# Reload of the saved residual stream before the first output projection: DMA grouping, completion semaphores, and the DVE residual loop

A Trainium2 kernel in raw Bass, reviewed for correctness before it was run.

## The reference

~~~python
import jax, jax.numpy as jnp
from jax import lax
import numpy as np
D_MODEL = 1024
BATCH = 1
SEQ = 1024
DEPTH = 2
DEC_BATCH = 8
DEC_SEQ = 1
PAST_LEN = 4096
PAGE_SIZE = 128
N_EVEN = (DEPTH + 1) // 2
N_ODD = DEPTH // 2
N_MOD = 6
EPS = 1e-6
NEG = -1e30
CONV_CH = D_MODEL // 2
CONV_W = 3
HG_WIDTH = D_MODEL // 2
HG_DK = 128
HG_HEADS = HG_WIDTH // HG_DK
HG_CHUNK = 64
EVEN_SPLITS = (CONV_CH, 2 * CONV_CH, 3 * CONV_CH, 3 * CONV_CH + HG_WIDTH,
               3 * CONV_CH + 2 * HG_WIDTH, 3 * CONV_CH + 3 * HG_WIDTH)
EVEN_IN = 3 * CONV_CH + 4 * HG_WIDTH
EVEN_OUT = CONV_CH + HG_WIDTH
MLA_HEADS = 8
NOPE = 128
ROPE_D = 64
V_D = 128
Q_LORA = 384
KV_LORA = 256
ROPE_THETA = 10000.0
MLA_SCALE = (NOPE + ROPE_D) ** -0.5
Q_BLOCK = 128
D_FF = ((8 * D_MODEL // 3 + 255) // 256) * 256
kernel_name = 'hybrid_conv_hgrn2_mla_adaln_decode_step'
F32 = jnp.float32
def rmsnorm(x, g):
    xf = x.astype(F32)
    y = xf * lax.rsqrt(jnp.mean(xf * xf, axis=-1, keepdims=True) + EPS)
    return (y * g.astype(F32)).astype(x.dtype)
def adaln_mod(c, w, b):
    m = jax.nn.silu(c) @ w + b
    return [t[:, None, :] for t in jnp.split(m, N_MOD, axis=-1)]
def modulate(x, g, shift, scale):
    return rmsnorm(x, g) * (1 + scale) + shift
def rope(x, pos):
    half = ROPE_D // 2
    inv = ROPE_THETA ** (-jnp.arange(half, dtype=F32) / half)
    ang = pos.astype(F32)[:, None] * inv[None, :]
    cos = jnp.cos(ang)[None, :, None, :]
    sin = jnp.sin(ang)[None, :, None, :]
    x1 = x[..., :half].astype(F32)
    x2 = x[..., half:].astype(F32)
    return jnp.concatenate([x1 * cos - x2 * sin, x1 * sin + x2 * cos], axis=-1).astype(x.dtype)
def short_conv(u, buf, w):
    T = u.shape[1]
    p = jnp.concatenate([buf.astype(u.dtype), u], axis=1)
    y = w[0] * p[:, 0:T]
    for j in range(1, CONV_W):
        y = y + w[j] * p[:, j:j + T]
    return y, p[:, -(CONV_W - 1):]
def hgrn_gates(q_pre, f_pre, lb):
    N, T, _ = q_pre.shape
    fp = f_pre.astype(F32)
    sig = jax.nn.sigmoid(fp)
    logf = jnp.log(lb + (1 - lb) * sig)
    k = (1 - lb) * jax.nn.sigmoid(-fp)
    q = jax.nn.silu(q_pre.astype(F32)) * (HG_DK ** -0.5)
    shp = (N, T, HG_HEADS, HG_DK)
    return q.reshape(shp), k.reshape(shp), logf.reshape(shp)
def hgrn_chunked(q, k, v, logf):
    N, T, H, K = q.shape
    n = T // HG_CHUNK
    def chunks(a):
        return a.reshape(N, n, HG_CHUNK, H, a.shape[-1]).transpose(1, 0, 3, 2, 4)
    causal = jnp.tril(jnp.ones((HG_CHUNK, HG_CHUNK), bool))[:, :, None]
    def step(S, inp):
        qc, kc, vc, gc = inp
        G = jnp.cumsum(gc, axis=2)
        o = jnp.einsum('nhtk,nhkv->nhtv', qc * jnp.exp(G), S)
        decay = jnp.exp(jnp.where(causal, G[:, :, :, None] - G[:, :, None], NEG))
        A = jnp.einsum('nhtk,nhsk,nhtsk->nhts', qc, kc, decay)
        o = o + jnp.einsum('nhts,nhsv->nhtv', A, vc)
        GL = G[:, :, -1:]
        S = jnp.exp(GL[:, :, 0])[..., None] * S + jnp.einsum('nhsk,nhsv->nhkv', kc * jnp.exp(GL - G), vc)
        return S, o
    S0 = jnp.zeros((N, H, K, v.shape[-1]), F32)
    S, o = lax.scan(step, S0, (chunks(q), chunks(k), chunks(v), chunks(logf)))
    o = o.transpose(1, 0, 3, 2, 4).reshape(N, T, H, v.shape[-1])
    return o, S
def hgrn_recurrent(q, k, v, logf, S0):
    def step(S, inp):
        qt, kt, vt, gt = inp
        S = jnp.exp(gt)[..., None] * S + kt[..., None] * vt[..., None, :]
        return S, jnp.einsum('nhk,nhkv->nhv', qt, S)
    tm = lambda a: jnp.moveaxis(a, 1, 0)
    S, o = lax.scan(step, S0.astype(F32), (tm(q), tm(k), tm(v), tm(logf)))
    return jnp.moveaxis(o, 0, 1), S
def even_mixer(h, conv_buf, S0, w_in, conv_w, lb, gnorm, w_out):
    N, T, _ = h.shape
    z = h @ w_in
    bg, cg, xv, qp, fp, ip, gp = jnp.split(z, EVEN_SPLITS, axis=-1)
    conv_y, new_buf = short_conv(cg * xv, conv_buf, conv_w)
    a_out = bg * conv_y
    q, k, logf = hgrn_gates(qp, fp, lb)
    v = ip.astype(F32).reshape(N, T, HG_HEADS, HG_DK)
    if S0 is None:
        o, S = hgrn_chunked(q, k, v, logf)
    else:
        o, S = hgrn_recurrent(q, k, v, logf, S0)
    o = rmsnorm(o, gnorm) * jax.nn.silu(gp.astype(F32).reshape(N, T, HG_HEADS, HG_DK))
    b_out = o.reshape(N, T, HG_WIDTH).astype(h.dtype)
    y = jnp.concatenate([a_out, b_out], axis=-1) @ w_out
    return y, new_buf, S
def mla_project(h, pos, w_dqkv, q_norm, w_uq, kv_norm, w_uk):
    N, T, _ = h.shape
    d = h @ w_dqkv
    cq = rmsnorm(d[..., :Q_LORA], q_norm)
    ckv = rmsnorm(d[..., Q_LORA:Q_LORA + KV_LORA], kv_norm)
    kr = rope(d[..., Q_LORA + KV_LORA:][:, :, None], pos)[:, :, 0]
    q = (cq @ w_uq).reshape(N, T, MLA_HEADS, NOPE + ROPE_D)
    q_lat = jnp.einsum('nthd,chd->nthc', q[..., :NOPE], w_uk)
    q_rope = rope(q[..., NOPE:], pos)
    return q_lat, q_rope, ckv, kr
def latent_scores(q_lat, q_rope, ckv, kr):
    s = jnp.einsum('nthc,nsc->nhts', q_lat, ckv) + jnp.einsum('nthr,nsr->nhts', q_rope, kr)
    return s.astype(F32) * MLA_SCALE
def mla_out(ctx, w_uv, w_o):
    N, T = ctx.shape[:2]
    o = jnp.einsum('nthc,chv->nthv', ctx, w_uv)
    return o.reshape(N, T, MLA_HEADS * V_D) @ w_o
def mla_prompt_attend(q_lat, q_rope, ckv, kr):
    T = q_lat.shape[1]
    outs = []
    for i in range(T // Q_BLOCK):
        lo, hi = i * Q_BLOCK, (i + 1) * Q_BLOCK
        s = latent_scores(q_lat[:, lo:hi], q_rope[:, lo:hi], ckv[:, :hi], kr[:, :hi])
        mask = jnp.arange(hi)[None, :] <= jnp.arange(lo, hi)[:, None]
        p = jax.nn.softmax(jnp.where(mask, s, NEG), axis=-1).astype(ckv.dtype)
        outs.append(jnp.einsum('nhts,nsc->nthc', p, ckv[:, :hi]))
    return jnp.concatenate(outs, axis=1)
def mla_sample_attend(q_lat, q_rope, ckv_new, kr_new, ckv_past, kr_past):
    T = q_lat.shape[1]
    P = ckv_past.shape[1]
    s_past = latent_scores(q_lat, q_rope, ckv_past, kr_past)
    s_new = latent_scores(q_lat, q_rope, ckv_new, kr_new)
    s_new = jnp.where(jnp.tril(jnp.ones((T, T), bool)), s_new, NEG)
    p = jax.nn.softmax(jnp.concatenate([s_past, s_new], axis=-1), axis=-1).astype(ckv_new.dtype)
    return (jnp.einsum('nhts,nsc->nthc', p[..., :P], ckv_past)
            + jnp.einsum('nhts,nsc->nthc', p[..., P:], ckv_new))
def swiglu(h, w_gu, w_down):
    g, u = jnp.split(h @ w_gu, 2, axis=-1)
    return (jax.nn.silu(g) * u) @ w_down
def setup_inputs(seed: int = 0) -> dict:
    key = jax.random.key(seed)
    ks = iter(jax.random.split(key, 40))
    nrm = lambda shape, scale: jax.random.normal(next(ks), shape, F32) * scale
    D = D_MODEL
    n_pages = PAST_LEN // PAGE_SIZE
    n_used = DEC_BATCH * n_pages
    n_phys = n_used + (n_used + 3) // 4
    page_table = jax.random.permutation(next(ks), n_phys)[:n_used].reshape(DEC_BATCH, n_pages).astype(jnp.int32)
    return {
        'x_prompt': nrm((BATCH, SEQ, D), 1.0),
        'x_sample': nrm((DEC_BATCH, DEC_SEQ, D), 1.0),
        'c_prompt': nrm((BATCH, D), 1.0),
        'c_sample': nrm((DEC_BATCH, D), 1.0),
        'cache_conv': nrm((N_EVEN, DEC_BATCH, CONV_W - 1, CONV_CH), 1.0),
        'state_hgrn': nrm((N_EVEN, DEC_BATCH, HG_HEADS, HG_DK, HG_DK), 0.5),
        'cache_ckv': nrm((N_ODD, n_phys, PAGE_SIZE, KV_LORA), 1.0),
        'cache_krope': nrm((N_ODD, n_phys, PAGE_SIZE, ROPE_D), 1.0),
        'page_table': page_table,
        'w_ada': nrm((DEPTH, D, N_MOD * D), 0.5 * D ** -0.5),
        'b_ada': nrm((DEPTH, N_MOD * D), 0.01),
        'norm_mix': 1.0 + nrm((DEPTH, D), 0.02),
        'norm_ffn': 1.0 + nrm((DEPTH, D), 0.02),
        'w_in_even': nrm((N_EVEN, D, EVEN_IN), D ** -0.5),
        'conv_w': nrm((N_EVEN, CONV_W, CONV_CH), CONV_W ** -0.5),
        'hg_lb_logits': nrm((N_EVEN, HG_WIDTH), 0.5),
        'hg_gnorm': 1.0 + nrm((N_EVEN, HG_DK), 0.02),
        'w_out_even': nrm((N_EVEN, EVEN_OUT, D), EVEN_OUT ** -0.5),
        'w_dqkv': nrm((N_ODD, D, Q_LORA + KV_LORA + ROPE_D), D ** -0.5),
        'q_norm': 1.0 + nrm((N_ODD, Q_LORA), 0.02),
        'w_uq': nrm((N_ODD, Q_LORA, MLA_HEADS * (NOPE + ROPE_D)), Q_LORA ** -0.5),
        'kv_norm': 1.0 + nrm((N_ODD, KV_LORA), 0.02),
        'w_uk': nrm((N_ODD, KV_LORA, MLA_HEADS, NOPE), KV_LORA ** -0.5),
        'w_uv': nrm((N_ODD, KV_LORA, MLA_HEADS, V_D), KV_LORA ** -0.5),
        'w_o': nrm((N_ODD, MLA_HEADS * V_D, D), (MLA_HEADS * V_D) ** -0.5),
        'w_gu': nrm((DEPTH, D, 2 * D_FF), D ** -0.5),
        'w_down': nrm((DEPTH, D_FF, D), D_FF ** -0.5),
        'norm_final': 1.0 + nrm((D,), 0.02),
    }
def reference(x_prompt, x_sample, c_prompt, c_sample, cache_conv, state_hgrn, cache_ckv, cache_krope,
              page_table, w_ada, b_ada, norm_mix, norm_ffn, w_in_even, conv_w, hg_lb_logits, hg_gnorm,
              w_out_even, w_dqkv, q_norm, w_uq, kv_norm, w_uk, w_uv, w_o, w_gu, w_down, norm_final):
    Bp, Tp, _ = x_prompt.shape
    Bs, Ts, _ = x_sample.shape
    past_len = page_table.shape[1] * PAGE_SIZE
    pos_p = jnp.arange(Tp)
    pos_s = past_len + jnp.arange(Ts)
    lb_sm = jax.nn.softmax(hg_lb_logits.astype(F32), axis=0)
    lb_all = jnp.concatenate([jnp.zeros_like(lb_sm[:1]), jnp.cumsum(lb_sm, axis=0)[:-1]], axis=0)
    xp, xs = x_prompt, x_sample
    conv_p, hg_p, ckv_p, kr_p = [], [], [], []
    conv_s, hg_s, ckv_s, kr_s = [], [], [], []
    for l in range(DEPTH):
        j = l // 2
        mp = adaln_mod(c_prompt, w_ada[l], b_ada[l])
        ms = adaln_mod(c_sample, w_ada[l], b_ada[l])
        hp = modulate(xp, norm_mix[l], mp[0], mp[1])
        hs = modulate(xs, norm_mix[l], ms[0], ms[1])
        if l % 2 == 0:
            zero_buf = jnp.zeros((Bp, CONV_W - 1, CONV_CH), hp.dtype)
            yp, bp_, Sp = even_mixer(hp, zero_buf, None, w_in_even[j], conv_w[j], lb_all[j],
                                     hg_gnorm[j], w_out_even[j])
            ys, bs_, Ss = even_mixer(hs, cache_conv[j], state_hgrn[j], w_in_even[j], conv_w[j],
                                     lb_all[j], hg_gnorm[j], w_out_even[j])
            conv_p.append(bp_)
            hg_p.append(Sp)
            conv_s.append(bs_)
            hg_s.append(Ss)
        else:
            qlp, qrp, ckvp, krp = mla_project(hp, pos_p, w_dqkv[j], q_norm[j], w_uq[j], kv_norm[j], w_uk[j])
            yp = mla_out(mla_prompt_attend(qlp, qrp, ckvp, krp), w_uv[j], w_o[j])
            qls, qrs, ckvs, krs = mla_project(hs, pos_s, w_dqkv[j], q_norm[j], w_uq[j], kv_norm[j], w_uk[j])
            ckv_past = cache_ckv[j, page_table].reshape(Bs, past_len, KV_LORA)
            kr_past = cache_krope[j, page_table].reshape(Bs, past_len, ROPE_D)
            ys = mla_out(mla_sample_attend(qls, qrs, ckvs, krs, ckv_past, kr_past), w_uv[j], w_o[j])
            ckv_p.append(ckvp)
            kr_p.append(krp)
            ckv_s.append(ckvs)
            kr_s.append(krs)
        xp = xp + mp[2] * yp
        xs = xs + ms[2] * ys
        hp = modulate(xp, norm_ffn[l], mp[3], mp[4])
        hs = modulate(xs, norm_ffn[l], ms[3], ms[4])
        xp = xp + mp[5] * swiglu(hp, w_gu[l], w_down[l])
        xs = xs + ms[5] * swiglu(hs, w_gu[l], w_down[l])
    y_prompt = rmsnorm(xp, norm_final)
    y_sample = rmsnorm(xs, norm_final)
    return (y_prompt, y_sample, jnp.stack(conv_p), jnp.stack(hg_p), jnp.stack(ckv_p), jnp.stack(kr_p),
            jnp.stack(conv_s), jnp.stack(hg_s), jnp.stack(ckv_s), jnp.stack(kr_s))
_drawn_inputs = setup_inputs
def setup_inputs(seed=0):
    import zlib
    import numpy as np
    out = dict(_drawn_inputs(seed))
    spreads = {}
    factors = {'cache_ckv': 7.556,
     'cache_krope': 8.0,
     'b_ada': 2.752,
     'norm_ffn': 7.129,
     'hg_gnorm': 8.0,
     'q_norm': 8.0,
     'kv_norm': 8.29,
     'norm_final': 9.668}
    for name, (base, spread) in spreads.items():
        noise = np.random.default_rng([zlib.crc32(name.encode()), seed]).standard_normal(out[name].shape)
        drawn = base * np.exp(spread * noise) if base else spread * noise
        out[name] = __import__('jax').numpy.asarray(drawn.astype(out[name].dtype))
    for name, factor in factors.items():
        out[name] = (out[name] * factor).astype(out[name].dtype)
    return out
~~~

## The kernel before

This version failed with a semaphore race:

~~~text
SemaphoreRace: DVE (I-32771) waits for semaphore $143 x_back >= 16, which can be met by SP (I-326) (incremented it to 16) and also by SP (I-338) (incremented it to 112): on hardware the wait may pass after either.
~~~

Parts that the change does not touch are left out, as marked.

~~~python
from contextlib import ExitStack
import concourse.bass as bass
import numpy as np
from concourse import mybir
F = mybir.dt.float32
R = mybir.dt.float32r
I32 = mybir.dt.int32
ACT = mybir.ActivationFunctionType
ALU = mybir.AluOpType
AX = mybir.AxisListType
RMAX = bass.bass_isa.ReduceOp.max
P = 128
D = 1024
KT = D // P
T = 1024
NS = 8
N = T + NS
NC = 3
CW = N // NC
LASTP = CW - NS
TB = T // P
EPS = 1e-6
CG = 4
GC = P // CG
NEG = -1e30
HEADS = 4
CH = 64
NCH = T // CH
BL = 8
NBL = T // BL
CB = CH // BL
FF = 2816
FT = FF // P
FFN_CHUNKS = [(0, 6), (6, 6), (12, 5), (17, 5)]
MH = 8
ROPE = 64
HR = ROPE // 2
CT = 2
QT = 3
MLA_SCALE = (P + ROPE) ** -0.5
PAGES = 32
ST = 8
STEPS = TB
PW = CT * P + ROPE
O0 = QT + CT
PIECES = [(d, h * NBL // 2, NBL // 2) for d in range(4) for h in range(2)] + [(d, 0, NBL) for d in range(4, BL)]
AW = 256
ADA_SHIFT_SCALE = 2 * KT // 2
ADA_MIX = 3 * KT // 2
ADA_LAYER = 6 * KT // 2
G_IN = 0
G_OUT = G_IN + 7 * HEADS
G_FFN0 = G_OUT + KT
FFN_SLOTS = 2 * FT + KT * len(FFN_CHUNKS)
G_LAT = G_FFN0 + FFN_SLOTS
G_PAIR = G_LAT + 6
PAIR_SLOTS = 6 + KT
PAIRS = MH // 2
G_FFN1 = G_PAIR + PAIRS * PAIR_SLOTS
G_END = G_FFN1 + FFN_SLOTS
Z_ORDER = [4, 3, 5, 1, 2, 0, 6]
SLOT_F, SLOT_Q, SLOT_V, SLOT_CG, SLOT_XV, SLOT_BG, SLOT_G = range(7)
READY0 = (0, 0, 2)
BC = (9, 8)
WK = 9
ROWS0 = KT - 1
NORMS = [KT, KT, KT, QT, CT, KT, KT]
SQ_BASE = [NC * sum(NORMS[:i]) for i in range(len(NORMS) + 1)]
ADD_BASE = [NC * sum(n - 1 for n in NORMS[:i]) for i in range(len(NORMS) + 1)]
SS_BANKS = {0: (7, 3, 7), 1: (7, 3, 7), 2: (7, 3, 5), 3: (7, 5, 6), 4: (3, 4, 7), 5: (7, 3, 5), 6: (7, 3, 5)}
SS_AFTER = {(0, 2): KT, (1, 2): 3 * KT + KT, (4, 2): 9 * KT + QT}
SAMPLE_NORM = {0: 0, 1: 1, 2: 2, 5: 3}
HI_MIX, HI_OUT, HI_FFN0, HI_LAT, HI_CQ, HI_CKV, HI_FFN1 = (NC * n for n in (0, KT, 2 * KT, 3 * KT, 4 * KT, 4 * KT + QT, 4 * KT + QT + CT))
def row_tiles(g):
    if g >= G_FFN1:
        return row_tiles(g - G_FFN1 + G_FFN0) if g < G_END else KT
    if g >= G_PAIR:
        u = (g - G_PAIR) % PAIR_SLOTS
        return QT if u < 3 else CT if u < 5 else 2 * CT if u == 5 else 2
    if G_FFN0 <= g < G_LAT:
        g -= G_FFN0
        for _, n in FFN_CHUNKS:
            if g < 2 * n:
                return KT
            g -= 2 * n
            if g < KT:
                return n
            g -= KT
    return KT
FILLS = []
for _d in range(STEPS):
    FILLS += [("ropes", _d), ("keys", _d, 0)] + ([("probs", _d - 1)] if _d > 0 else []) + [("keys", _d, f) for f in (1, 2, 3)]
FILLS += [("probs", STEPS - 1), ("peaks",), ("weights",), ("sums",)]
FILL = {key: i for i, key in enumerate(FILLS)}
NF = len(FILLS)
def unit(u):
    d, small = divmod(u, 2)
    return (d % 2, d // 2, True) if small else (d % 2, TB - 1 - d // 2, False)
class InOrder:
    def __init__(self, eng, sem):
        self.eng, self.sem, self.base, self.n = eng, sem, 0, 0
    def put(self, ins):
        ins.then_inc(self.sem, 1)
        self.n += 1
    def wait(self):
        self.eng.wait_ge(self.sem, self.base + self.n if not isinstance(self.base, int) else self.base + self.n)
    def __call__(self, ins):
        self.put(ins)
        self.wait()
    def enter(self, i, per):
        self.start, self.per = self.base + self.n, per
        self.base, self.n = i * per + self.start, 0
    def leave(self, turns):
        assert self.n == self.per, (self.n, self.per)
        self.base, self.n = self.start + turns * self.per, 0
def cols(c):
    return slice(c * CW, (c + 1) * CW)
def one(ap):
    return ap.rearrange("p o n -> p (o n)")
def trunk(nc, x_prompt, x_sample, c_prompt, c_sample, cache_conv, state_hgrn, cache_ckv, cache_krope,
          page_table, w_ada, b_ada, norm_mix, norm_ffn, w_in_even, conv_w, hg_gnorm, w_out_even, w_dqkv,
          q_norm, w_uq, kv_norm, w_uk, w_uv, w_o, w_gu, w_down, norm_final, rope_cos, rope_sin,
          y_prompt, y_sample, conv_prompt, hgrn_prompt, ckv_prompt, krope_prompt,
          conv_sample, hgrn_sample, ckv_sample, krope_sample):
    ctx = ExitStack()
    with ctx:
        def sb(name, shape, dt=F):
            return ctx.enter_context(nc.sbuf_tensor(name, shape, dt))
        def sem(name):
            return ctx.enter_context(nc.semaphore(name))
        xT = sb("xT", [P, KT, N])
        hh = sb("hh", [P, KT, N], R)
        hl = sb("hl", [P, KT, N], R)
        w_at = nc.sbuf_base
        wst = [sb(f"wst{b}", [P, KT, P]) for b in range(2)]
        whi = [sb(f"whi{b}", [P, KT, P], R) for b in range(2)]
        wlo = [sb(f"wlo{b}", [P, KT, P], R) for b in range(2)]
        ident = sb("ident", [P, P])
        ones = sb("ones", [P, P])
        vec0 = sb("vec0", [P, P])
# ... lines 141 to 154 left out
        ARENA = 75648
# ... lines 156 to 201 left out
        NH = 6
# ... lines 203 to 283 left out
        UQ = MH * (P + ROPE)
# ... lines 285 to 291 left out
        wuvw = lay("tail", "wuvw", [P, CT, MH * P])
        own = lay("tail", "own", [P, D])
        ytok = [lay("fin", f"ytok{b}", [P, D]) for b in range(2)]
        x_rest = nc.dram_tensor("x_rest", [P, KT, N], F).ap()
        crow = lay("fin", "crow", [72, P])
        low = [ctx.enter_context(nc.psum_tensor(f"bank{i}", [P, 512], F)) for i in range(NC)]
        w34 = ctx.enter_context(nc.psum_tensor("bank34", [P, 1024], F))
        w56 = ctx.enter_context(nc.psum_tensor("bank56", [P, 1024], F))
        b7 = ctx.enter_context(nc.psum_tensor("bank7", [P, 512], F))
        bank = [t[:] for t in low] + [w[:, 512 * j:512 * j + 512] for w in (w34, w56) for j in range(2)] + [b7[:]]
        sbank = [w34, w56]
        vecs_loaded, x_loaded, ident_ready = map(sem, ("vecs_loaded", "x_loaded", "ident_ready"))
        vec_bank, vec_ready, xt_bank, xt_act, xt_dve = map(sem, ("vec_bank", "vec_ready", "xt_bank", "xt_act", "xt_dve"))
        ada_part = sem("ada_part")
        siluc_ready, ada_used, ada_copied, ada_back, ada_bank, mod_ready = map(
            sem, ("siluc_ready", "ada_used", "ada_copied", "ada_back", "ada_bank", "mod_ready"))
        ada_loaded = [sem(f"ada_loaded{b}") for b in range(2)]
        w_loaded = [sem(f"w_loaded{b}") for b in range(2)]
        w_hi, w_split = sem("w_hi"), sem("w_split")
        bank_ready = [sem(f"bank_ready{c}") for c in range(NC)]
        bank_free = [sem(f"bank_free{c}") for c in range(NC)]
        sq_ready, acc_ready, ss_ready, rt_ready, rs_ready, ht_ready = map(
            sem, ("sq_ready", "acc_ready", "ss_ready", "rt_ready", "rs_ready", "ht_ready"))
        us_ready, ush_ready, ls_ready = map(sem, ("us_ready", "ush_ready", "ls_ready"))
        hi_ready, lo_ready = sem("hi_ready"), sem("lo_ready")
        dve_order, x_order, pool_order = sem("dve_order"), sem("x_order"), sem("pool_order")
        turns = sem("turns")
        x_saved, x_back = sem("x_saved"), sem("x_back")
        qsig_ready, gsig_ready = sem("qsig_ready"), sem("gsig_ready")
        ki_ready, ki_used, qe_ready, e_ready = map(sem, ("ki_ready", "ki_used", "qe_ready", "e_ready"))
        a_ready, a_taken, wk_half, wk_ready, wk_free = map(sem, ("a_ready", "a_taken", "wk_half", "wk_ready", "wk_free"))
        bc_ready = [sem(f"bc_ready{b}") for b in range(2)]
        bc_free = [sem(f"bc_free{b}") for b in range(2)]
        st_ready, o_ready, o_taken, dv_ready, s_new = map(sem, ("st_ready", "o_ready", "o_taken", "dv_ready", "s_new"))
        oacc_ready, hsq_ready, hrt_ready, y_ready = map(sem, ("oacc_ready", "hsq_ready", "hrt_ready", "y_ready"))
        s0_loaded, st_saved, so_saved = sem("s0_loaded"), sem("st_saved"), sem("so_saved")
        act_ready, ahi_ready, alo_ready = map(sem, ("act_ready", "ahi_ready", "alo_ready"))
        rope_loaded, sw_ready, kr_ready, kr2_ready, cqs_ready = map(
            sem, ("rope_loaded", "sw_ready", "kr_ready", "kr2_ready", "cqs_ready"))
        tk_ready, tk_taken = sem("tk_ready"), sem("tk_taken")
        tk_saved = [sem(f"tk_saved{b}") for b in range(4)]
        wuq_loaded, wuk_loaded, wuv_loaded, ptab_loaded, wow_loaded = map(
            sem, ("wuq_loaded", "wuk_loaded", "wuv_loaded", "ptab_loaded", "wow_loaded"))
        qs_ready, qs_sw, qs_taken, wt_ready, wt_taken, ql_ready = map(
            sem, ("qs_ready", "qs_sw", "qs_taken", "wt_ready", "wt_taken", "ql_ready"))
        page_in = [sem(f"page_in{q}") for q in range(4)]
        rope_in = [sem(f"rope_in{q}") for q in range(4)]
        fill_ready, fill_out, q_ready, ds_ready, dn_ready, dp_ready, pv_ready, da_ready, dw_ready, lm_ready = map(
            sem, ("fill_ready", "fill_out", "q_ready", "ds_ready", "dn_ready", "dp_ready", "pv_ready", "da_ready", "dw_ready", "lm_ready"))
        os_ready, os_taken, own_part, own_taken, xs_bank, xs_ready = map(
            sem, ("os_ready", "os_taken", "own_part", "own_taken", "xs_bank", "xs_ready"))
        masks_ready, newmask_ready, knew_ready, sw_used, p_used = map(
            sem, ("masks_ready", "newmask_ready", "knew_ready", "sw_used", "p_used"))
        vx_ready, vx_taken, sc_ready, nb_ready, p_ready, pn_ready = map(
            sem, ("vx_ready", "vx_taken", "sc_ready", "nb_ready", "p_ready", "pn_ready"))
# ... lines 347 to 357 left out
        def _(sp):
# ... lines 359 to 371 left out
                                 (rows1[8:20, :], conv_w.rearrange("o w (j p) -> (o w j) p", p=P)),
                                 (rows1[20:21, :], hg_gnorm),
                                 (rows1[21:24, :], q_norm.rearrange("o (i p) -> (o i) p", p=P)),
                                 (rows1[24:26, :], kv_norm.rearrange("o (i p) -> (o i) p", p=P)),
                                 (rows1[26:34, :], c_prompt.rearrange("o (i p) -> (o i) p", p=P)),
                                 (rows1[34:98, :], c_sample.rearrange("n (i p) -> (n i) p", p=P)),
                                 (rows2[:], cache_conv.rearrange("o n w (j p) -> (o n w j) p", p=P))):
                    sp.dma_start(dst, src).then_inc(vecs_loaded, 16)
                for i in range(TB):
                    sp.dma_start(xtok[:, i, :], x_prompt[0, i * P:(i + 1) * P, :]).then_inc(x_loaded, 16)
                sp.dma_start(xstok[:], x_sample.rearrange("n o d -> (n o) d")).then_inc(x_loaded, 16)
                with nc.sync.Fori(0, ADA_MIX // 2) as i:
                    for b in range(2):
                        load_ada(0, 2 * i + b, b)
            def mixer():
                win = w_in_even[0].rearrange("(k p) (z j m) -> p k z j m", p=P, z=7, m=P)
                for h in range(HEADS):
                    for u in range(7):
                        g = G_IN + 7 * h + u
                        load(g, g % 2, wst[g % 2][:], win[:, :, Z_ORDER[u], h, :])
                        if u == 4:
                            sp.wait_ge(so_saved, 16 * h + 16)
                            sp.dma_start(s0[:], state_hgrn[0, :, h].rearrange("n k v -> k n v")).then_inc(s0_loaded, 16)
            def out_proj():
                wout = w_out_even[0].rearrange("(k p) (j m) -> p k j m", p=P, m=P)
                for b in range(2):
                    load(G_OUT + b, b, wst[b][:], wout[:, :, b, :])
                for k in range(KT):
                    sp.wait_ge(lo_ready, HI_OUT + ROWS0 * (NC - 1) + k + 1 if k < ROWS0 else HI_FFN0)
                    sp.dma_start(xT[:, k, :], x_rest[:, k, :]).then_inc(x_back, 16)
                sp.wait_ge(st_saved, 16 * HEADS + 16)
                sp.wait_ge(so_saved, 16 * HEADS + 16)
                with nc.sync.Fori(1, KT // 2) as i:
                    for b in range(2):
                        load(2 * i + G_OUT + b, b, wst[b][:], wout[:, :, bass.ds(2 * i + b, 1), :].rearrange("p k o m -> p k (o m)"))
                        for e in range(2):
                            load_ada(0, 4 * i + ADA_MIX - 4 + 2 * b + e, e)
            def ffn(l, g0):
                wgu = w_gu[l].rearrange("(k p) (z f m) -> p k z f m", p=P, z=2, m=P)
                wdn = w_down[l].rearrange("(f p) (j m) -> p f j m", p=P, m=P)
                g = g0
                for f0, n in FFN_CHUNKS:
                    with nc.sync.Fori(0, n) as i:
                        for b in range(2):
                            load(2 * i + g + b, b, wst[b][:], wgu[:, :, b, bass.ds(i + f0, 1), :].rearrange("p k o m -> p k (o m)"))
                            if l == 0 and f0 < ADA_LAYER // 2:
                                load_ada(1, 2 * i + 2 * f0 + b, b)
                    g += 2 * n
                    with nc.sync.Fori(0, KT // 2) as i:
                        for b in range(2):
                            load(2 * i + g + b, b, wst[b][:, 0:n, :],
                                 wdn[:, f0:f0 + n, bass.ds(2 * i + b, 1), :].rearrange("p k o m -> p k (o m)"))
                    g += KT
            def latents():
                wd = w_dqkv[0].rearrange("(k p) m -> p k m", p=P)
                def weights(u):
                    w = ROPE if u == 5 else P
                    load(G_LAT + u, u % 2, wst[u % 2][:, :, 0:w], wd[:, :, u * P:u * P + w])
                weights(0)
                weights(1)
                sp.wait_ge(bank_ready[NC - 1], G_LAT + READY0[NC - 1])
                sp.dma_start(rc[:], rope_cos).then_inc(rope_loaded, 16)
                sp.dma_start(rsn[:], rope_sin).then_inc(rope_loaded, 16)
                for u in range(2, 6):
                    weights(u)
            def pair_weights(r, first, end):
                wq = w_uq[0].rearrange("(k p) (r e m) -> p k r e m", p=P, e=2, m=P + ROPE)
                wk = w_uk[0].rearrange("(k p) (r e) m -> p k r e m", p=P, e=2)
# ... lines 440 to 460 left out
            def page_step(r, d):
                at = [sp.value_load(ptab[0:1, (r * STEPS + d) * ST + j:(r * STEPS + d) * ST + j + 1], min_val=0,
                                    max_val=cache_ckv.shape[1] - 1) for j in range(ST)]
                for j, page in enumerate(at):
# ... lines 465 to 467 left out
                    sp.dma_start(pk[q][:, j % CG, :], cache_ckv[0, bass.ds(page, 1)].rearrange("o p c -> p (o c)")
                                 ).then_inc(page_in[q], 16)
            def tokens_out(first, end):
                for i in range(first, end):
                    b = i % 4
# ... lines 473 to 481 left out
            def pairs():
                pair_weights(0, 0, 2)
                sp.wait_ge(lo_ready, HI_CQ)
                sp.dma_start(wukw[:], w_uk[0].rearrange("(k p) h m -> p k (h m)", p=P)).then_inc(wuk_loaded, 16)
                sp.wait_ge(bank_ready[NC - 1], G_LAT + 6 + READY0[NC - 1])
                for k in range(QT):
                    sp.dma_start(wuqw[k], w_uq[0, k * P:(k + 1) * P, :]).then_inc(wuq_loaded, 16)
# ... lines 489 to 535 left out
        def _(pool):
            order = InOrder(pool, pool_order)
            def split_at(g0, i, u, nk, per):
                b = (g0 + u) % 2
                pool.wait_ge(w_loaded[b], 32 * ((g0 + u) // 2 + 1) + i * (16 * per))
                pool.wait_ge(bank_ready[NC - 1], i * per + g0 + u + 1)
                pool.sem_inc(turns, 1)
                nc.gpsimd.tensor_copy(whi[b][:, 0:nk, :], wst[b][:, 0:nk, :]).then_inc(w_hi, 1)
                pool.wait_ge(w_hi, i * per + g0 + u + 1)
                nc.gpsimd.tensor_tensor(wlo[b][:, 0:nk, :], wst[b][:, 0:nk, :], whi[b][:, 0:nk, :].bitcast(F),
                                        ALU.subtract).then_inc(w_split, 1)
# ... lines 547 to 549 left out
            def low_half(n, dst_k, c, src):
                pool.wait_ge(hi_ready, n + 1)
                nc.gpsimd.tensor_tensor(hl[:, dst_k, cols(c)], src, hh[:, dst_k, cols(c)].bitcast(F),
                                        ALU.subtract).then_inc(lo_ready, 1)
            def add_squares(inst, k):
                for c in range(NC):
# ... lines 556 to 561 left out
            def model_lows(hi0):
                for c in range(NC):
                    w = CW if c < NC - 1 else LASTP
                    for k in range(KT):
                        pool.wait_ge(hi_ready, hi0 + KT * c + k + 1)
                        at = slice(c * CW, c * CW + w)
                        nc.gpsimd.tensor_tensor(hl[:, k, at], htmp[(KT * c + k) % NH][:, 0:w], hh[:, k, at].bitcast(F),
                                                ALU.subtract).then_inc(lo_ready, 1)
            def setup():
                nc.gpsimd.memset(ones[:], 1.0).then_inc(ident_ready, 1)
# ... lines 572 to 685 left out
        def _(act):
# ... lines 687 to 735 left out
            def setup():
                for k in range(KT):
                    act.wait_ge(xt_bank, 2 * k + 2)
                    nc.scalar.copy(xT[:, k, T // 2:T], bank[(2 * k + 1) % 6]).then_inc(xt_act, 1)
                act.wait_ge(vec_ready, 2)
                nc.scalar.activation(siluc[:].rearrange("p k n -> p n k"), cT, ACT.Silu).then_inc(siluc_ready, 1)
# ... lines 742 to 755 left out
                sample_highs(0)
                act.dma_start(x_rest, xT[:]).then_inc(x_saved, 16)
            def split_high(g):
                b = g % 2
                act.wait_ge(w_loaded[b], 32 * (g // 2 + 1))
                act.wait_ge(bank_ready[NC - 1], g + 1)
                nc.scalar.copy(whi[b][:], wst[b][:]).then_inc(w_hi, 1)
            def head_norm(h):
# ... lines 764 to 777 left out
            def mixer():
                for h in range(HEADS):
                    s = G_IN + 7 * h
                    def filled(u, c):
                        act.wait_ge(bank_ready[c], s + u + 1 + READY0[c])
                    def tokens(task, dst):
                        act.wait_ge(wk_ready, WK * h + task + 1)
# ... lines 785 to 809 left out
                    split_high(s + 7)
                    act.wait_ge(x_saved, 16)
                    for c in range(NC):
                        filled(SLOT_G, c)
                        nc.scalar.activation(xT[:, h + HEADS, cols(c)], bank[c][:, 0:CW], ACT.Sigmoid).then_inc(gsig_ready, 1)
                        if c == 0:
                            act.wait_ge(s_new, h + 1)
# ... lines 817 to 841 left out
            def ffn(l, g0, inst, ht0):
# ... lines 843 to 846 left out
                for f0, n in FFN_CHUNKS:
                    act.wait_ge(bank_ready[NC - 1], g + READY0[NC - 1])
                    with_ada = l == 0 and f0 < ADA_LAYER // 2
                    with nc.scalar.Fori(0, n) as i:
                        m0 = i * 3 + 3 * (FT * l + f0)
                        for c in range(NC):
                            act.wait_ge(bank_ready[c], 2 * i + g + 1 + READY0[c])
                            act.wait_ge(act_ready, m0 + c + 1)
                            nc.scalar.activation(sil[c][:], bank[c][:, 0:CW], ACT.Silu).then_inc(bank_free[c], 1)
# ... lines 856 to 868 left out
            def latents():
                act.wait_ge(mod_ready, 4)
                model_norm(2, 48, 2)
                for u in range(QT + CT):
                    for c in range(NC):
                        if u == QT + CT - 1:
                            root(3, c, 1.0 / (QT * P))
                        act.wait_ge(bank_ready[c], G_LAT + u + 1 + READY0[c])
                        nc.scalar.copy(craw[:, u, cols(c)], bank[c][:, 0:CW]).then_inc(bank_free[c], 1)
                        act.wait_ge(bank_free[c], G_LAT + u + 2)
# ... lines 879 to 882 left out
                for c in range(NC):
                    act.wait_ge(bank_ready[c], G_LAT + 5 + 1 + READY0[c])
                    for k in range(QT):
                        act.wait_ge(ht_ready, 72 + QT * c + k + 1)
# ... lines 887 to 889 left out
            def projections(r, between=lambda step: None):
                g = r * PAIR_SLOTS + G_PAIR
                def out_of(u, c, dst):
                    act.wait_ge(bank_ready[c], g + u + 1 + READY0[c])
                    nc.scalar.copy(dst, bank[c][:, 0:CW]).then_inc(bank_free[c], 1)
                act.wait_ge(bank_free[NC - 1], g + 1)
# ... lines 896 to 899 left out
                for c in range(NC):
                    act.wait_ge(bank_ready[c], g + 2 + 1 + READY0[c])
                    act.wait_ge(sw_used, r * NC + c + 1)
                    swap_halves(sw[c][:], bank[c][:, 0:CW], 4, sw_ready)
# ... lines 904 to 1035 left out
        def _(dve):
# ... lines 1037 to 1047 left out
            def model_norm(inst, ht0, hi0, which, after=None):
                l, s = divmod(which, 2)
                a, shift = amp[:, which], mod[:, l, 24 * s:24 * s + KT]
                for c in range(NC):
                    rs_c = column_roots(inst, c)
                    w = CW if c < NC - 1 else LASTP
                    for k in range(KT):
                        m = KT * c + k
                        if m >= NH:
                            dve.wait_ge(lo_ready, hi0 + m - NH + 1)
                        v.scalar_tensor_tensor(htmp[m % NH][:, 0:w], xT[:, k, c * CW:c * CW + w], a[:, k, 0:1], rs_c[:, 0:w],
                                               ALU.mult, ALU.mult).then_inc(ht_ready, 1)
# ... lines 1060 to 1065 left out
                v.tensor_tensor(hl[:, :, T:N], us[:], hh[:, :, T:N].bitcast(F), ALU.subtract).then_inc(ls_ready, 1)
            def add_to_x(c, m, gate, src, turn, order=order):
                w = CW if c < NC - 1 else LASTP
                if c == NC - 1:
# ... lines 1070 to 1078 left out
                else:
                    ins.then_inc(bank_free[c], 1)
            def modulation(group, l, first, end, norms):
                dve.wait_ge(ada_bank, group + 1)
                order(v.tensor_tensor(mod[:, l, first:end], bank[6][:, first * 9:end * 9].rearrange("p (i n) -> p i n", n=9),
# ... lines 1084 to 1088 left out
            def setup():
# ... lines 1090 to 1093 left out
                for k in range(KT):
                    dve.wait_ge(xt_bank, 2 * k + 1)
                    v.tensor_copy(xT[:, k, 0:T // 2], bank[(2 * k) % 6]).then_inc(xt_dve, 1)
                dve.wait_ge(xt_bank, 2 * KT + 1)
                v.tensor_copy(xT[:, :, T:N], bank[7][:, 0:KT * NS].rearrange("p (k n) -> p k n", k=KT)).then_inc(xt_dve, 1)
                dve.wait_ge(ident_ready, 2)
                order(v.tensor_copy(sel[:], ident[:, 0:1 + NS]))
# ... lines 1101 to 1109 left out
            def mixer():
# ... lines 1111 to 1114 left out
                head_tail(HEADS - 1)
            def blocks(t, first=0, n=NBL):
                return t[:, first * BL:(first + n) * BL].rearrange("p (b t) -> p b t", t=BL)
            def head_tail(h):
# ... lines 1119 to 1132 left out
            def head(h):
                s = G_IN + 7 * h
                def filled(u, c):
                    dve.wait_ge(bank_ready[c], s + u + 1 + READY0[c])
                def evacuated(u, c):
                    dve.wait_ge(bank_free[c], s + u + 1 + 1)
# ... lines 1139 to 1181 left out
                def product(n):
# ... lines 1183 to 1191 left out
                    v.tensor_tensor(ed[n % 2][:, 0:nb * w].rearrange("p (b t) -> p b t", t=w), blocks(mq, first, nb)[:, :, d:BL],
                                    blocks(hk, first, nb)[:, :, 0:w], ALU.mult).then_inc(e_ready, 1)
                def weigh(n):
                    d, first, nb = PIECES[n]
# ... lines 1196 to 1280 left out
                wc = [convT[:, w, h:h + 1] for w in range(3)]
                dve.wait_ge(x_saved, 16)
                y = one(yc[:, :, 0:T])
                order(v.tensor_scalar(y, ug[:, 2:2 + T], wc[2], None, ALU.mult))
# ... lines 1285 to 1289 left out
                    order(v.scalar_tensor_tensor(y, cconv[:, :, w, h], wc[w], y,
                                                 ALU.mult, ALU.add))
                order.put(v.tensor_copy(cout[:, 0, :, h], ug[:, T:2 + T]))
                order.put(v.tensor_copy(cout[:, 1:1 + NS, 1, h], ug[:, 2 + T:2 + N]))
                gated_conv(0)
                dve.wait_ge(s0_loaded, 16 * h + 16)
                order(v.tensor_tensor(s0[:], s0[:], hf[:, T:N].unsqueeze(2).to_broadcast([P, NS, P]), ALU.mult))
                gated_conv(1)
                sample_states(0)
                sample_states(1)
                dve.sem_inc(s_new, 1)
                gated_conv(2)
                states(0)
                split_low(s + 7)
                out_gate(0)
                states(1)
                dve.wait_ge(bc_ready[0], BC[0] * h + 7 + 1)
                v.tensor_copy(oacc[:, T:N], bank[6][:, 0:NS]).then_inc(bc_free[0], 1)
                out_gate(1)
                states(2)
                out_gate(2)
                states(3)
                dve.sem_inc(st_ready, 1)
                split_low(s + 8)
            def out_proj():
                dve.wait_ge(st_saved, 16 * HEADS + 16)
                dve.wait_ge(so_saved, 16 * HEADS + 16)
                residual_slots(G_OUT, 2 * KT, 0, True)
            def residual_slots(g, gate_at, l, reloaded=False):
                with nc.vector.Fori(0, KT // 2) as i:
                    order.enter(i, 4)
                    for b in range(2):
                        if reloaded:
                            dve.wait_ge(x_back, 32 * i + 16 * b + 16)
                        for c in range(NC):
                            s = 2 * i + b + g
                            dve.wait_ge(bank_ready[c], s + 1 + READY0[c])
                            add_to_x(c, 2 * i + b, mod[:, l, gate_at:gate_at + KT, :], bank[c], s + 1)
                    order.leave(KT // 2)
            def ffn(l, g0, inst, ht0, hi0):
                if l == 0:
                    modulation(2, 0, 3 * KT, 6 * KT, (1,))
                model_norm(inst, ht0, hi0, 2 * l + 1, {0: own_rows, 1: sample_residual} if l == 1 else None)
                g = g0
                for f0, n in FFN_CHUNKS:
                    with nc.vector.Fori(0, n) as i:
                        m0 = i * 3 + 3 * (FT * l + f0)
                        for c in range(NC):
                            dve.wait_ge(bank_free[c], 2 * i + g + 1 + 1)
                            dve.wait_ge(bank_ready[c], 2 * i + g + 2 + READY0[c])
                            dve.wait_ge(alo_ready, m0 + c + 1)
                            v.tensor_tensor(atmp[c][:], sil[c][:], bank[c][:, 0:CW], ALU.mult).then_inc(act_ready, 1)
                            dve.wait_ge(act_ready, m0 + c + 1 + NC)
                            dve.sem_inc(bank_free[c], 1)
                    g += 2 * n
                    residual_slots(g, 5 * KT, l)
                    g += KT
            def rope(dst, c, src, rows, done, turn):
                s = sw[c][0:rows, :]
                order(v.tensor_tensor(s, s, rsn[0:rows, cols(c)], ALU.mult))
                v.tensor_tensor(dst, src, rc[0:rows, cols(c)], ALU.mult).then_inc(bank_free[c], 1)
                dve.wait_ge(bank_free[c], turn + 1)
                v.tensor_tensor(dst, dst, s, ALU.add).then_inc(done, 1)
            def latents():
                modulation(3, 1, 0, 6 * KT, (0, 1))
                model_norm(2, 48, HI_LAT, 2)
# ... lines 1356 to 1375 left out
            def values(r, c):
                if c < NC:
                    dve.wait_ge(bank_ready[c], r * PAIR_SLOTS + G_PAIR + 5 + 1 + READY0[c])
                    v.tensor_copy(vv[:, 2 * c:2 * c + 2, :], bank[c].rearrange("p (b m) -> p b m", b=2)).then_inc(bank_free[c], 1)
                else:
# ... lines 1381 to 1530 left out
            def outputs(r):
                g = r * PAIR_SLOTS + G_PAIR + 6
                gate = mod[:, 1, 2 * KT:3 * KT, :]
                for m in range(KT):
                    for c in range(NC):
                        w = CW if c < NC - 1 else LASTP
                        x = xT[:, m, c * CW:c * CW + w]
                        dve.wait_ge(bank_ready[c], g + m + 1 + READY0[c])
                        v.scalar_tensor_tensor(x, bank[c][:, 0:w], gate[:, m, 0:1], x, ALU.mult, ALU.add).then_inc(bank_free[c], 1)
                    if m == 0:
# ... lines 1541 to 1614 left out
        def _(pe):
# ... lines 1616 to 1620 left out
            def part(g, b, c, nk, hi, lo, ready=None, ready_k=None, rows=P, w=CW):
# ... lines 1622 to 1626 left out
                for k in range(nk):
# ... lines 1628 to 1630 left out
                    last = three(bank[c][0:rows, 0:w], whi[b][:, k, 0:rows], wlo[b][:, k, 0:rows], hi[:, k, at],
                                 lo[:, k, at], k == 0, k == nk - 1)
                last.then_inc(bank_ready[c], 1)
            def slot(g, b, nk, hi, lo, ready=None, after=None, rows=P):
                for c in range(NC):
# ... lines 1636 to 1638 left out
            def two_slots(g, nk, hi, lo, ready=None, ready_k=None, after=None, late_sums=None):
                for b, c in ((0, 0), (0, 1), (1, 0), (0, 2), (1, 1), (1, 2)):
# ... lines 1641 to 1647 left out
                    if after:
                        after(b, c)
            def sums(inst, first=0, end=NC):
                for c in range(first, end):
                    if (inst, c) in SS_AFTER:
                        pe.wait_ge(ht_ready, SS_AFTER[inst, c])
                    pe.wait_ge(acc_ready, ADD_BASE[inst] + NC * (NORMS[inst] - 2) + c + 1)
                    if inst == 5 and c == NC - 1:
                        pe.wait_ge(xs_ready, 1)
                        pe.wait_ge(own_taken, 2)
                    mm(bank[SS_BANKS[inst][c]][:, 0:CW], ones[:], acc_of[inst][c][:], start=True, stop=True).then_inc(ss_ready, 1)
            def lows_ready(hi0, nk):
                return lambda c: pe.wait_ge(lo_ready, hi0 + nk * (c + 1))
            def model_lows_ready(hi0, inst):
                def ready(c, k):
                    pe.wait_ge(lo_ready, hi0 + KT * c + k + 1)
                    if c == NC - 1 and k == 0:
                        pe.wait_ge(ls_ready, SAMPLE_NORM[inst] + 1)
# ... lines 1666 to 1683 left out
            def ada_done(n):
                pe.wait_ge(ada_back, n + 1)
                pe.sem_inc(ada_bank, 1)
            def ada_units(first, end):
                for a in range(first, end):
                    ada(a, a // 2, a % 2)
# ... lines 1690 to 1737 left out
            def head_sums(h):
                for c in range(2):
                    b = 1 - c
                    pe.wait_ge(bc_free[b], BC[b] * h + BC[b])
                    pe.wait_ge(hsq_ready, NC * h + c + 1)
                    mm(bank[6 + b][:, 0:CW], ones[:], hsq[c], start=True, stop=True).then_inc(bc_ready[b], 1)
                pe.wait_ge(wk_free, WK * h + 8 + 1)
                pe.wait_ge(hsq_ready, NC * h + 2 + 1)
                mm(bank[5][:, 0:CW], ones[:], hsq[2], start=True, stop=True).then_inc(wk_ready, 1)
            def head(h):
                s = G_IN + 7 * h
# ... lines 1749 to 1771 left out
                def broadcast(n):
# ... lines 1773 to 1775 left out
                    pe.wait_ge(e_ready, 12 * h + n + 1)
                    mm(bank[6 + n % 2][:, 0:w], ones[:], ed[n % 2][:, 0:w], start=True, stop=True).then_inc(bc_ready[n % 2], 1)
                def sample_values(n):
                    pe.wait_ge(bc_free[n], BC[n] * h + 6 + 1)
                    pe.wait_ge(dv_ready, h + 1)
                    mm(bank[6 + n][:], ones[:], ki[1][:, n * 512:(n + 1) * 512], start=True, stop=True).then_inc(bc_ready[n], 1)
                def outer(n):
                    pe.wait_ge(wk_free, WK * h + 4 + n + 1)
# ... lines 1784 to 1821 left out
            def out_proj():
                pe.wait_ge(w_split, G_OUT + 1 + 2)
                for c in range(NC):
                    pe.wait_ge(bank_free[c], G_OUT + 1)
                    for k in range(ROWS0):
                        pe.wait_ge(lo_ready, HI_OUT + ROWS0 * c + k + 1)
                        three(bank[c][:, 0:CW], whi[0][:, k, :], wlo[0][:, k, :], hh[:, k, cols(c)], hl[:, k, cols(c)], k == 0, False)
                    if c == 0:
# ... lines 1830 to 1832 left out
                for c in range(NC):
                    pe.wait_ge(lo_ready, HI_OUT + ROWS0 * NC + c + 1)
                    three(bank[c][:, 0:CW], whi[0][:, ROWS0, :], wlo[0][:, ROWS0, :], hh[:, ROWS0, cols(c)], hl[:, ROWS0, cols(c)],
                          False, True).then_inc(bank_ready[c], 1)
# ... lines 1837 to 2182 left out
_INS = ['x_prompt', 'x_sample', 'c_prompt', 'c_sample', 'cache_conv', 'state_hgrn', 'cache_ckv', 'cache_krope',
        'page_table', 'w_ada', 'b_ada', 'norm_mix', 'norm_ffn', 'w_in_even', 'conv_w', 'hg_gnorm', 'w_out_even',
        'w_dqkv', 'q_norm', 'w_uq', 'kv_norm', 'w_uk', 'w_uv', 'w_o', 'w_gu', 'w_down', 'norm_final']
_OUTS = [(1, T, D), (NS, 1, D), (1, 1, 2, 512), (1, 1, HEADS, P, P), (1, 1, T, CT * P), (1, 1, T, ROPE),
         (1, NS, 2, 512), (1, NS, HEADS, P, P), (1, NS, 1, CT * P), (1, NS, 1, ROPE)]
def rope_tables():
# ... lines 2189 to 2193 left out
    return (np.ascontiguousarray(np.tile(cos, (4, 1)), np.float32),
            np.ascontiguousarray(np.concatenate([-sin, sin, -sin, sin]), np.float32))
def kernel(**inputs):
# ... lines 2197 to 2202 left out
    for name, a in given.items():
        arrays[f"in_{name}"] = a
        args.append(nc.dram_tensor(f"in_{name}", a.shape, mybir.dt.from_np(a.dtype), kind="ExternalInput").ap())
    for i, shape in enumerate(_OUTS):
        args.append(nc.dram_tensor(f"out_{i}", shape, F, kind="ExternalOutput").ap())
# ... lines 2208 to 2211 left out
~~~

## The change

The mixer borrows `xT` as scratch, so the saved residual in `x_rest` must be brought back before the output projection adds to it. The reload is cut into three DMAs (rows 0-1, rows 2-6, row 7), each with its own completion semaphore, so that every wait can be met by exactly one transfer. The first pair of output rows is added as soon as its part is back. The remaining three pairs run in a loop that starts at 1, and the `InOrder` counter gains `enter_from` to keep its arithmetic right for that start.

~~~diff
--- before.py
+++ after.py
@@ -63,8 +63,9 @@
 READY0 = (0, 0, 2)
 BC = (9, 8)
 WK = 9
 ROWS0 = KT - 1
+X_PARTS = [(0, 2), (2, ROWS0), (ROWS0, KT)]
 NORMS = [KT, KT, KT, QT, CT, KT, KT]
 SQ_BASE = [NC * sum(NORMS[:i]) for i in range(len(NORMS) + 1)]
 ADD_BASE = [NC * sum(n - 1 for n in NORMS[:i]) for i in range(len(NORMS) + 1)]
 SS_BANKS = {0: (7, 3, 7), 1: (7, 3, 7), 2: (7, 3, 5), 3: (7, 5, 6), 4: (3, 4, 7), 5: (7, 3, 5), 6: (7, 3, 5)}
@@ -109,8 +110,11 @@
         self.wait()
     def enter(self, i, per):
         self.start, self.per = self.base + self.n, per
         self.base, self.n = i * per + self.start, 0
+    def enter_from(self, i, per, first):
+        self.start, self.per = self.base + self.n, per
+        self.base, self.n = i * per + (self.start - first * per), 0
     def leave(self, turns):
         assert self.n == self.per, (self.n, self.per)
         self.base, self.n = self.start + turns * self.per, 0
 def cols(c):
@@ -315,9 +319,10 @@
         us_ready, ush_ready, ls_ready = map(sem, ("us_ready", "ush_ready", "ls_ready"))
         hi_ready, lo_ready = sem("hi_ready"), sem("lo_ready")
         dve_order, x_order, pool_order = sem("dve_order"), sem("x_order"), sem("pool_order")
         turns = sem("turns")
-        x_saved, x_back = sem("x_saved"), sem("x_back")
+        x_saved = sem("x_saved")
+        x_back = [sem(f"x_back{p}") for p in range(len(X_PARTS))]
         qsig_ready, gsig_ready = sem("qsig_ready"), sem("gsig_ready")
         ki_ready, ki_used, qe_ready, e_ready = map(sem, ("ki_ready", "ki_used", "qe_ready", "e_ready"))
         a_ready, a_taken, wk_half, wk_ready, wk_free = map(sem, ("a_ready", "a_taken", "wk_half", "wk_ready", "wk_free"))
         bc_ready = [sem(f"bc_ready{b}") for b in range(2)]
@@ -395,11 +400,11 @@
             def out_proj():
                 wout = w_out_even[0].rearrange("(k p) (j m) -> p k j m", p=P, m=P)
                 for b in range(2):
                     load(G_OUT + b, b, wst[b][:], wout[:, :, b, :])
-                for k in range(KT):
-                    sp.wait_ge(lo_ready, HI_OUT + ROWS0 * (NC - 1) + k + 1 if k < ROWS0 else HI_FFN0)
-                    sp.dma_start(xT[:, k, :], x_rest[:, k, :]).then_inc(x_back, 16)
+                for p, (k0, k1_) in enumerate(X_PARTS):
+                    sp.wait_ge(lo_ready, HI_OUT + ROWS0 * (NC - 1) + k1_ if k1_ < KT else HI_FFN0)
+                    sp.dma_start(xT[:, k0:k1_, :], x_rest[:, k0:k1_, :]).then_inc(x_back[p], 16)
                 sp.wait_ge(st_saved, 16 * HEADS + 16)
                 sp.wait_ge(so_saved, 16 * HEADS + 16)
                 with nc.sync.Fori(1, KT // 2) as i:
                     for b in range(2):
@@ -1313,20 +1318,27 @@
                 split_low(s + 8)
             def out_proj():
                 dve.wait_ge(st_saved, 16 * HEADS + 16)
                 dve.wait_ge(so_saved, 16 * HEADS + 16)
-                residual_slots(G_OUT, 2 * KT, 0, True)
-            def residual_slots(g, gate_at, l, reloaded=False):
-                with nc.vector.Fori(0, KT // 2) as i:
-                    order.enter(i, 4)
-                    for b in range(2):
-                        if reloaded:
-                            dve.wait_ge(x_back, 32 * i + 16 * b + 16)
-                        for c in range(NC):
-                            s = 2 * i + b + g
-                            dve.wait_ge(bank_ready[c], s + 1 + READY0[c])
-                            add_to_x(c, 2 * i + b, mod[:, l, gate_at:gate_at + KT, :], bank[c], s + 1)
-                    order.leave(KT // 2)
+                dve.wait_ge(x_back[0], 16)
+                residual_pair(G_OUT, 2 * KT, 0, 0)
+                for p in range(1, len(X_PARTS)):
+                    dve.wait_ge(x_back[p], 16)
+                residual_slots(G_OUT, 2 * KT, 0, 1)
+            def residual_pair(g, gate_at, l, i):
+                for b in range(2):
+                    for c in range(NC):
+                        s = 2 * i + b + g
+                        dve.wait_ge(bank_ready[c], s + 1 + READY0[c])
+                        add_to_x(c, 2 * i + b, mod[:, l, gate_at:gate_at + KT, :], bank[c], s + 1)
+            def residual_slots(g, gate_at, l, first=0):
+                with nc.vector.Fori(first, KT // 2) as i:
+                    if first == 0:
+                        order.enter(i, 4)
+                    else:
+                        order.enter_from(i, 4, first)
+                    residual_pair(g, gate_at, l, i)
+                    order.leave(KT // 2 - first)
             def ffn(l, g0, inst, ht0, hi0):
                 if l == 0:
                     modulation(2, 0, 3 * KT, 6 * KT, (1,))
                 model_norm(inst, ht0, hi0, 2 * l + 1, {0: own_rows, 1: sample_residual} if l == 1 else None)
~~~

## The check

The check is the build for the chip, then a run in the instruction-level simulator with its race detector on. The run must end, and the outputs must be finite and agree with the reference within bounds. The ways it can end:

A. it passes
B. a data race: two accesses to the same memory (SBUF, PSUM or DRAM) that nothing orders, a PSUM bank conflict among them
C. a semaphore race: a wait that different increments can meet, or an increment or clear that is not ordered with a wait and can change what the wait sees
D. deadlock or hang: instructions wait on each other for ever, whether the build finds the cycle, the simulator stops, or the run times out
E. NaN or inf turns up in an output or on the way
F. wrong values: finite, but they differ from the reference by more than the check allows
G. a read of memory that was never written or still holds another tile's data, or an access out of bounds
H. the build refuses the kernel: no space, an operand or instruction that the hardware rules do not allow, or a check of the builder such as low-precision accumulation
I. the chip stops the program with an error

## The review, before the run

**The reported race.** Eight transfers shared `x_back`, and the DVE waited for intermediate multiples of 16. The Trainium skill (DMA: Bandwidth & Descriptors) explains why that is unsound: the engines of a DMA finish independently, so a later transfer's increments can fill the count of an earlier one. Now `.then_inc(x_back[p], 16)` runs once per `p`, each semaphore receives 16 in total, and each wait asks for 16. No second increment exists to meet any of the three waits. No other use of `x_back` appears in the shown code.

**When the reload may overwrite `xT`.** Lows are counted column-major over seven rows, then row 7.
- Part 0 has `k1_ = 2` and waits for `HI_OUT + 14 + 2`, which is rows 0 and 1 of the last column chunk.
- Part 1 has `k1_ = 7` and waits for `HI_OUT + 21`.
- Part 2 has `k1_ = 8` and waits for `HI_FFN0`, which is 48, or `HI_OUT + 24`.

Each wait equals the strictest of the old per-row waits in its group, so no transfer starts earlier than before. The `x_rest` read still follows the ACT wait on `x_saved` through `hi_ready` and `lo_ready`.

**DVE against transfers in flight.** Pair 0 touches only rows 0 and 1 of `xT`, after `x_back[0]`. Parts 1 and 2 write rows 2-7, which are disjoint bytes. The loop touches rows 2-7 only after both remaining waits.

**Deadlock.** The DVE now needs row 7 back before pair 1 rather than in the middle of pair 3. Slot 0 of the projection already contracts over row 7: PE waits for `HI_OUT + ROWS0 * NC + c + 1` before it raises `bank_ready[c]`. When pair 0 has consumed `bank_ready[2]`, `lo_ready` has reached 48. SP's wait for part 2 therefore depends on nothing the DVE has yet to do. SP still issues the reload after loading weight slots 0 and 1 and before the later loads.

**Counter arithmetic.** `order.leave` asserts four order steps per pair, two for each `b`. Pair 0 outside the loop adds 4 to `n`, giving start S.
- `enter_from` sets the base to `i * 4 + (S - 4)`, which is S at i = 1, S + 4 at i = 2 and S + 8 at i = 3.
- `leave(3)` ends at S + 12.

The total is 16, as before, so later absolute waits still line up. With `first=0`, the FFN callers still get `enter(i, 4)` and `leave(4)`.

**Bank counts.** Slots are `2 * i + b + g` with i = 0 unrolled and 1 to 3 looped. That is eight slots, each waiting once on every `bank_ready[c]`. The `bank_free` release inside `add_to_x` is unchanged.

**Scope and shapes.** `residual_pair` is defined after `out_proj` but in the same enclosing function, as `residual_slots` already was. The DMA slices match on both sides, `[128, 2, 1032]`, `[128, 5, 1032]` and `[128, 1, 1032]`, with no cast. SP already uses `Fori(1, KT // 2)`. Two more semaphores are needed. `x_back` was number 143 and is 44th in the list, so the numbering starts at 100; the visible list ends near 232 of 256.

**Numerics.** The same additions run on the same rows in the same order.

**Least trusted place.** `add_to_x` is now called with plain integers for `m` and `turn`, and nine lines of its body are not shown. If it indexes through `bass.ds(m, 1)`, an integer should give the same size-one dimension. A body that needs a loop expression would fail at build. The second doubt is the code after the projection: the earlier run stopped at the first `x_back` wait, so that run gives no evidence about what follows. The visible code there uses per-buffer semaphores or ordered turns, such as `tk_saved`, `page_in` and `w_loaded`.

A 0.77, B 0.06, C 0.06, D 0.03, E 0.01, F 0.03, G 0.01, H 0.03, I 0.00

Forecast: A

## The result

The version passed the check. It also gave the right result on a Trainium2 chip.

## Why

**The reload's completion counts.** The old code sent eight transfers through one semaphore and waited with `dve.wait_ge(x_back, 32 * i + 16 * b + 16)`. At i = 0 and b = 0 that is a wait for 16, the wait the tool named. It named one increment that reached 16 and one that reached 112. Since 112 is seven times 16, the second was the seventh transfer, k = 6. Nothing held that transfer back until the DVE had passed its wait.

The new code has `x_back = [sem(f"x_back{p}") for p in range(len(X_PARTS))]`, one transfer per semaphore, and waits only for 16. Each semaphore ends at 16, so reaching it means that transfer has landed. The earlier run failed on the shared semaphore and this run passed, so the two runs decide this point. Three transfers on one semaphore with waits at 16 and 48 would have brought the ambiguity back at 16 (not run).

**Overwriting the scratch in `xT`.** SP waits for `HI_OUT + ROWS0 * (NC - 1) + k1_`, or for `HI_FFN0` in the last part. With `HI_OUT` at 24 the three values are 40, 45 and 48. They equal the old per-row waits for rows 1, 6 and 7, the strictest of each group. Using `k0 + 1` in place of `k1_` would have let part 1 start at 41, four rows earlier than the old rule allowed for row 6 (not run).

**DVE adds beside transfers in flight.** `residual_pair(G_OUT, 2 * KT, 0, 0)` updates rows 0 and 1, which `x_back[0]` covers. The other two parts write rows 2 to 7. The loop that updates those rows stands after `for p in range(1, len(X_PARTS)): dve.wait_ge(x_back[p], 16)`. Had the first part held only row 0, the add on row 1 could have met a transfer still writing it (not run).

**Progress.** In code order, PE waits for `HI_OUT + ROWS0 * NC + c + 1` before it raises `bank_ready[c]` for slot 0. At c = 2 that value is 48. The DVE needs that bank in pair 0 and only then waits for parts 1 and 2. By then `lo_ready` has reached the value SP needs for part 2, so the later waits depend on no DVE work still to come.

**The order counter.** Let S be the count after the unrolled pair. `self.base, self.n = i * per + (self.start - first * per), 0` gives S, S + 4 and S + 8 for i = 1, 2, 3. `order.leave(KT // 2 - first)` then leaves S + 12. Plain `enter` would have given S + 4 at i = 1: at its first ordered wait in the loop the DVE would have asked for four more than it had raised the semaphore to, and hung on itself. `leave(KT // 2)` would have set the base four too high for the next ordered wait (neither was run). The assertion in `leave` checks the four steps of the looped pair; the unrolled pair calls the same function.

**What the evidence does not settle.** The results do not test each guard apart: no run removed a single wait. The earlier version shows only that the shared semaphore was refused. It does not say whether stale rows were ever read, or whether that version would have given right values.

## On a chip

This version did run right on a Trainium2 chip. What a simulator pass leaves open is the real order in which the engines of several DMAs finish: the Trainium skill's page on DMA bandwidth and descriptors says they finish independently and that only the full count means the data landed. One right run on a chip does not sample every such timing; here the confidence rests on the code giving each transfer its own semaphore.

## The review in hindsight

The forecast was right. The deciding step was "each semaphore receives 16 in total, and each wait asks for 16", which closes exactly the fault that the tool had reported. The second step that mattered was the arithmetic for `enter_from`: "which is S at i = 1, S + 4 at i = 2 and S + 8 at i = 3", with `leave(3)` ending at S + 12. That ruled out the hang that a loop starting at 1 could easily have caused.

The deadlock step was also worked out rather than assumed: it tied `bank_ready[2]` to a `lo_ready` of 48 and so to SP's last reload.

The two open doubts, plain integers passed to `add_to_x` and the code after the first refused wait, were stated as doubts and given modest chances. The passing run closed both.

## What to carry to other kernels

When a semaphore race comes from several DMAs that share one semaphore, give each waited-for group its own semaphore and wait for its full count; then check that the group's start condition is the strictest of its members' old conditions. When the first trip of a loop is unrolled, recompute every counter base for the new start and the new trip count, at entry and at exit. Also check that a wait moved earlier in program order depends on nothing the waiting engine has yet to do.
